# A change to a kernel

A Trainium2 kernel in raw Bass. Each change is traced through the code before it is run; then its result is given, and at the end why.

## The inputs

From the reference program:

~~~python
D_MODEL = 1024
BATCH = 1
SEQ = 512
DEPTH = 2
CHUNK = 64
Q_BLOCK = 128
EPS = 1e-6
NEG = -1e30
FOX_HEADS = 4
FOX_DIM = 64
DIFF_HEADS = 4
DIFF_QK = 64
DIFF_V = 2 * DIFF_QK
MLA_HEADS = 4
MLA_NOPE = 64
MLA_ROPE = 32
MLA_V = 64
MLA_Q_RANK = 256
MLA_KV_RANK = 128
ROPE_THETA = 10000.0
D_FF = 2816
CONV_W = 3
MIX_WIDTH = FOX_HEADS * FOX_DIM + DIFF_HEADS * DIFF_V + MLA_HEADS * MLA_V
IN_SIZES = (FOX_HEADS * FOX_DIM, FOX_HEADS * FOX_DIM, FOX_HEADS * FOX_DIM, FOX_HEADS,
            DIFF_HEADS * 2 * DIFF_QK, DIFF_HEADS * 2 * DIFF_QK, DIFF_HEADS * DIFF_V,
            MLA_Q_RANK, MLA_KV_RANK, MLA_ROPE)
IN_COLS = sum(IN_SIZES)
GRID_W = 64
CTX_LEN = 256
N_MIXERS = 4
F32 = jnp.float32
ML_HEADS = 4
ML_DK = 256
ML_DV = 512
ML_QK = ML_HEADS * ML_DK
ML_INNER = ML_HEADS * ML_DV
ML_CHUNK = 64
ML_SPLITS = (ML_QK, 2 * ML_QK, 2 * ML_QK + ML_INNER, 2 * ML_QK + 2 * ML_INNER, 2 * ML_QK + 3 * ML_INNER)
ML_PROJ = 2 * ML_QK + 3 * ML_INNER + 4 * ML_HEADS
def setup_inputs(seed=0):
    out = dict(first_inputs(seed))
    for name, value in second_inputs(seed + 1).items():
        if name != "x":
            out[name + "_2"] = value
    return out
def setup_inputs(seed=0):
    import zlib
    import numpy as np
    out = dict(_drawn_inputs(seed))
    spreads = {}
    factors = {'diff_norm_g': 3.795,
     'q_norm_g': 8.0,
     'kv_norm_g': 8.0,
     'ln2_g': 2.869,
     'conv_b': 2.844,
     'final_g': 2.731,
     'ada_b_2': 4.021,
     'norm_g_2': 8.0,
     'ml_head_g_2': 8.0,
     'at_q_g_2': 8.0,
     'at_k_g_2': 8.0,
     'at_sink_2': 8.0}
    for name, (base, spread) in spreads.items():
        noise = np.random.default_rng([zlib.crc32(name.encode()), seed]).standard_normal(out[name].shape)
        drawn = base * np.exp(spread * noise) if base else spread * noise
        out[name] = __import__('jax').numpy.asarray(drawn.astype(out[name].dtype))
    for name, factor in factors.items():
        out[name] = (out[name] * factor).astype(out[name].dtype)
    return out
~~~

## The kernel

This version passes the check below. Parts that the changes do not touch are left out, as marked.

~~~python
from contextlib import ExitStack
import math
import numpy as np
import concourse.bass as bass
from concourse import mybir
F32 = mybir.dt.float32
F32R = mybir.dt.float32r
ALU = mybir.AluOpType
ACT = mybir.ActivationFunctionType
AX_X = mybir.AxisListType.X
P = 128
D = 1024
KT = D // P
T = 512
TC = 256
TA = T + TC
NT = T // P
NA = TA // P
DEPTH = 2
EPS = 1e-6
NEG = -1e30
D_FF = 2816
FT = D_FF // P
# ... lines 24 to 39 left out
def weight_jobs():
    jobs = []
    def add(key, src, layer, k0, kn, cols):
        jobs.append((key, src, layer, k0, kn, cols))
    for l in range(DEPTH):
# ... lines 45 to 56 left out
        for part in (1, 2):
            for j in range(2):
# ... lines 59 to 66 stand in the diff
    def add_mo(f, *parts):
# ... lines 68 to 93 left out
    units, of, split = [], {}, 0
    for n, (key, src, layer, k0, kn, cols) in enumerate(jobs):
# ... lines 96 to 107 left out
    at, n = {}, 0
# ... lines 109 to 112 left out
        at[name] = n
        n += width
    return at, n
PC, NPRM = param_columns()
# ... lines 117 to 123 stand in the diff
ED, EX, MMX, ACOL, SGZ, SEL, PICK = 18432, 22016, 23808, 24576, 24800, 25568, 25664
NC, NF = 22528, 23552
ASB, ATT, ATV, AKR, AKH, AKL, AQS, APT, AZ = 0, 4096, 5504, 7040, 8576, 10112, 11648, 15744, 20864
# ... lines 127 to 133 stand in the diff
    if d == 0:
# ... lines 135 to 166 left out
def pieces_of(s):
    return PIECES[s % 16] if s < 32 else LAST_PIECES[s - 32] if s < 37 else ()
# ... lines 169 to 175 left out
def program(nc, wts, prm, tab1, tab3, xt, ct, cv, out, known):
    counts, names = {}, {}
    def tick(engine, *keys):
        counts[engine] = counts.get(engine, 0) + 1
        for k in keys:
            assert (engine, k) not in names, (engine, k)
            names[(engine, k)] = counts[engine]
        return 1
    def at(engine, *key):
        if known is None:
            return 1
        return known[(engine, key)]
    def now(engine):
        return counts[engine]
# ... lines 190 to 196 left out
    with ExitStack() as ctx:
        base = -(-nc.sbuf_base // 64) * 64
        total = SLOTS * SLOT + 2 * SPLIT_SLOTS * SLOT + 3 * KT * T + 4 * T + NPRM + 10 + 512 + ARENA
        ctx.enter_context(nc.sbuf_tensor("slab", [P, total + 16], F32))
# ... lines 201 to 214 left out
        xL = grid(place("xL", KT * T)[0], T)
        hh_t, hh_off = place("hh", KT * T, F32R)
        hl_t, hl_off = place("hl", KT * T, F32R)
        hH, hLo = grid(hh_t, T), grid(hl_t, T)
        nsq_t, nsq_off = place("norm_sq", 2 * T)
        norm_sq = grid(nsq_t, T)
        nacc_t, nacc_off = place("norm_acc", T)
        norm_acc = nacc_t[:]
        rstd = place("rstd", T)[0][:]
        norm_tmp = place("norm_tmp", 2 * T, F32, nacc_off)[0]
        prmt = place("prmt", NPRM)[0]
        ones = place("ones", P)[0]
        st = place("st", 224)[0]
# ... lines 228 to 256 left out
        ps = ctx.enter_context(nc.psum_tensor("ps", [P, 8, 512], F32))
        psf = ps[:].rearrange("p b n -> p (b n)")
        pe_done = ctx.enter_context(nc.semaphore("pe_done"))
        act_done = ctx.enter_context(nc.semaphore("act_done"))
        dve_done = ctx.enter_context(nc.semaphore("dve_done"))
# ... lines 262 to 264 left out
        prm_loaded = ctx.enter_context(nc.semaphore("prm_loaded"))
        rest_loaded = ctx.enter_context(nc.semaphore("rest_loaded"))
        x_loaded = [ctx.enter_context(nc.semaphore(f"x_loaded{i}")) for i in range(KT // 2)]
# ... lines 268 to 272 left out
        def cut(off, *shape):
            n = 1
            for s in shape:
                n *= s
            v = arena[:, off:off + n]
            if len(shape) == 2:
                v = v.rearrange("p (a b) -> p a b", b=shape[1])
            if len(shape) == 3:
                v = v.rearrange("p (a b c) -> p a b c", b=shape[1], c=shape[2])
            return v
        def col(name, i=0, n=1):
            return prmt[:, PC[name] + i:PC[name] + i + n]
        idn = col("idn", 0, P)
        conv = prmt[:, PC["conv"]:PC["conv"] + DEPTH * 8 * FT].rearrange("p (l j m) -> p l j m", l=DEPTH, j=4)
        modv = mod[:].rearrange("p (l m j) -> p l m j", l=DEPTH, j=2)
        mscv = msc[:].rearrange("p (l j m) -> p l j m", l=DEPTH, j=2)
        mx1 = st[:, 0:16]
        rs1 = st[:, 16:32]
# ... lines 291 to 296 stand in the diff
        arc = st[:, 144:160]
        nsk = st[:, 160:176]
        aqs = st[:, 176:192]
        aks = st[:, 192:216]
        qs_sets, kh_sets, kl_sets = [[place(f"{name}{n}", 2 * T, F32R, ar + o + 1024 * x)[0][:].rearrange(
            "p (a b) -> p a b", a=2) for n, o in enumerate((QKA, QKB))] for x, name in enumerate(("qs", "kh", "kl"))]
        v_sets = [cut(VA, NT, 256), cut(VB, NT, 256), cut(VA, NT, 256)]
        ob_sets = [cut(OBA, NT, 256), cut(OBA + 1024, NT, 256), cut(CB, NT, 256), cut(OBA, NT, 256)]
        cn = cut(CN, 3, T)
# ... lines 306 to 310 left out
        sbuf, ptb = cut(SBF, 4, T), cut(PTB, 3, T)
        fgx, fgt, fgs, fgc = (cut(BF, T), cut(BF + T, T), cut(BF + 2 * T, T), cut(CUM, T))
        cb = cut(CB, 4, T)
        yb = cut(YB, 3, T)
# ... lines 315 to 319 left out
        acc_t = place("acc", 2 * TA, F32, nsq_off)[0]
# ... lines 321 to 333 stand in the diff
        emr = prmt[0:36, PC["conv"]:PC["conv"] + TA]
        acol, sgz, sel = cut(ACOL, NA, 36), cut(SGZ, TA), cut(SEL, 72)
        gates = {n: cut(ED + TA * i, TA) for i, n in enumerate(["li", "lf", "f", "a", "fm", "t1", "t2"])}
        xsq = [acc[0], sgz]
# ... lines 338 to 344 left out
        atq = nsq_t[:].rearrange("p (t c) -> p t c", t=NT)
        atmp = norm_tmp[:].rearrange("p (i c) -> p i c", i=2)
        def keys_of(i):
            return [2 + j for j in range(max(0, i - 1), min(NT, i + 2))] + [0, 1]
        ada_ring = [cut(ADAW + SLOT * i, SLOT) for i in range(ADA_SLOTS)]
        crow, ada_dump = cut(CROW, 2, D), cut(ADAD, D)
        def raw(u):
            return ada_ring[turn[u] % ADA_SLOTS] if u in ada_units else wring[:, turn[u] % SLOTS, :]
        def loaded(u):
            return ada_loaded[turn[u] % ADA_SLOTS] if u in ada_units else slot_loaded[turn[u] % SLOTS]
# ... lines 355 to 369 left out
        before = {t: (order[i - 1] if i else None) for i, t in enumerate(order)}
# ... lines 371 to 373 left out
        def norm_bank(tag):
# ... lines 375 to 380 stand in the diff
        def _(sp):
            for u, (n, k0, kn, w, split) in enumerate(units_w):
                i = turn[u]
                if u in ada_units:
                    if i >= ADA_SLOTS:
                        sp.wait_ge(dve_done, at("dve", "ada", ada_units[i - ADA_SLOTS]))
                    if i % 24 < ADA_SLOTS:
                        sp.wait_ge(dve_done, at("dve", "ot", i // 24, KT - 1, 1))
                elif i >= SLOTS:
                    last = main_units[i - SLOTS]
                    if last in split_no:
# ... lines 392 to 403 stand in the diff
            sp.wait_ge(out_stored, 16 * KT)
        @block.tensor
        def _(pe):
            sems = {"act": act_done, "dve": dve_done, "pool": pool_done}
            readers = {}
            def claim(banks, *reader):
                for b in banks:
                    if b in readers and readers[b] != reader:
                        pe.wait_ge(sems[readers[b][0]], at(*readers[b]))
                    readers[b] = reader
# ... lines 414 to 418 left out
            def project(key, outs, ready=None, start=True, stop=True, claims=None):
                us = []
# ... lines 421 to 424 left out
                first, last = us[0][1], us[-1][1] + us[-1][2] - 1
# ... lines 426 to 453 left out
            def views(key):
                us = []
# ... lines 456 to 473 left out
            def lat(cols):
                return rows(cols, lambda k: hH[:, k, :], lambda k: hLo[:, k, :])
# ... lines 476 to 481 left out
            def side(i):
                return slice(128 * i, 128 * i + 128)
# ... lines 484 to 487 left out
            def stir(b, n, by=idn):
                if b in readers:
                    reader = readers.pop(b)
# ... lines 491 to 504 stand in the diff
                    pe.wait_ge(pool_done, at("pool", "acc", tag, nt - 1))
                else:
                    pe.wait_ge(act_done, at("act", "sq", tag, 0))
                b = norm_bank(tag)
                claim([b], "act", "ln", tag)
# ... lines 510 to 531 stand in the diff
                    if k0 == 0:
                        claim([b], "dve", x + "l", l, n)
                    product(ps[:, b, :], lat(slice(0, 128)), [(u, k0, kn, [r[:, k0:k0 + kn, :] for r in v])],
                            *([(x, l, n), ("used", u)] if k0 + kn == KT else []), start=k0 == 0, stop=k0 + kn == KT)
                def value_tile(j, t, b, k0=0, kn=KT):
                    us = views(("v", l, j))
# ... lines 538 to 545 left out
                    product(ps[:, b, 0:256], lat_toks(t), part, *([("v", l, j, t)] if end else []),
                            *([("used", x[0]) for x in us] if end and t == NT - 1 else []), start=k0 == 0, stop=end)
                tile_part("k", 0, 6, 0, KT)
                norm(("cq", l))
                pe.wait_ge(dve_done, at("dve", "cum", l))
# ... lines 551 to 556 stand in the diff
                    value_tile(0, t, 4 + 2 * (t % 2))
                def turn_out(k, b, *blocks):
                    claim([b], "dve", "ot", l, k, blocks[-1] // 3)
# ... lines 560 to 569 left out
                def out_part(part, m, b):
                    j, c = divmod(m, 4) if part else divmod(m, 2)
                    us = views(("wo", l, part, j))
# ... lines 573 to 676 left out
                turn_out(7, 1, 3)
# ... lines 678 to 693 stand in the diff
                        claim([b + i], "dve", "xd", l, 2 * j + i)
# ... lines 695 to 721 left out
            for k in range(KT):
                pe.wait_ge(dve_done, at("dve", "hl", ("mL", 0), k))
                u, first, _, v = query_units[k // 4]
# ... lines 725 to 748 left out
            def project_qk(h, j):
                pairs = (0, 3) if j == 0 else ((2, 0) if h else (3, 0))
                us = views(("mqk", h, j))
# ... lines 752 to 1040 left out
        def _(act):
            def split(key, part=slice(None)):
                for u in units_of[key][part]:
                    n, k0, kn, w, sn = units_w[u]
                    act.wait_ge(loaded(u), loads(u))
                    if sn >= SPLIT_SLOTS:
                        act.wait_ge(pe_done, at("pe", "used", unit_of_split[sn - SPLIT_SLOTS]))
                    nc.scalar.activation(wh[:, sn % SPLIT_SLOTS, :kn * w], raw(u)[:, :kn * w],
                                         ACT.Copy).then_inc(act_done, tick("act", ("hi", u)))
            def square(tag, m, key=None, scale=1.0):
# ... lines 1051 to 1060 left out
                sq, acc, _ = scratch(tag)
# ... lines 1062 to 1064 left out
            def high(tag, dst, j=0, tiles=None):
                _, nt, w, _ = norms[tag]
                sq = scratch(tag)[0]
                for m in tiles or range(nt):
                    act.wait_ge(dve_done, at("dve", "ht", tag, m))
                    if tag[0] in ("mC", "mL"):
                        nc.scalar.activation(dst[:, m, :], sq[:, m % 2, :w], ACT.Identity,
                                             bias=modv[:, tag[1], m, j:j + 1]).then_inc(
                            act_done, tick("act", ("hh", tag, m)))
                    else:
                        nc.scalar.activation(dst[:, m, :], sq[:, m % 2, :w], ACT.Copy).then_inc(
                            act_done, tick("act", ("hh", tag, m)))
            def root(tag):
                _, nt, w, width = norms[tag]
                act.wait_ge(pe_done, at("pe", "norm", tag))
                if before[tag]:
                    act.wait_ge(dve_done, at("dve", *last_scaled(before[tag])))
                rs = scratch(tag)[2][:, :w]
                nc.scalar.activation(rs, ps[:, norm_bank(tag), :w], ACT.Ln,
                                     bias=col("eps2" if tag == ("mL", 0) else "eps"), scale=1.0 / width).then_inc(
                    act_done, tick("act", ("ln", tag)))
                act.wait_ge(act_done, now("act"))
                nc.scalar.activation(rs, rs, ACT.Exp, scale=-0.5).then_inc(
# ... lines 1088 to 1111 stand in the diff
                        act_done, tick("act"))
                    act.wait_ge(act_done, now("act"))
                    nc.scalar.activation(fgn[:, 0:8], fgn[:, 0:8], ACT.Exp, scale=0.5).then_inc(
                        act_done, tick("act", ("fgn",)))
# ... lines 1116 to 1128 stand in the diff
                        if x == "q":
                            nc.scalar.activation(qs_sets[n % 2][r, i, :], ps[r, b, :], ACT.Copy).then_inc(
                                act_done, tick("act", *([("qh", l, n)] if i else [])))
                        else:
                            for d in (slice(0, 64), slice(64, 128)):
                                nc.scalar.activation(kh_sets[n % 2][d, i, :], ps[r, b, :], ACT.Copy).then_inc(
                                    act_done, tick("act", *([("kh", l, n)] if i and d.start else [])))
                def evacuate_v(j, t, b):
# ... lines 1137 to 1143 stand in the diff
                act.wait_ge(act_done, now("act"))
                nc.scalar.activation(fgt[0:4], fgt[0:4], ACT.Exp, scale=-1.0).then_inc(act_done, tick("act"))
# ... lines 1146 to 1181 left out
                def follow1(s):
# ... lines 1183 to 1227 left out
                    if s in splits:
                        key = splits[s]
# ... lines 1230 to 1258 left out
                split(("up", l, 0), first)
                act.wait_ge(dve_done, at("dve", "ot", l, KT - 1, 1))
                act.dma_start(crow.rearrange("p a b -> p (a b)"), cv).then_inc(crow_loaded, 16)
# ... lines 1262 to 1271 stand in the diff
                    if m == 0:
                        split(("up", l, 1), second)
# ... lines 1274 to 1285 stand in the diff
                        act.wait_ge(dve_done, at("dve", "conv", l, m - 1))
                        nc.scalar.activation(gu[:, m - 1, :], yb[:, (m - 1) % 3, :], ACT.Silu).then_inc(
                            act_done, tick("act", ("silu", l, m - 1)))
                    elif m > FT:
                        act.wait_ge(dve_done, at("dve", "gu", l, m - 1 - FT))
                        nc.scalar.activation(gu_h[:, m - 1 - FT, :], yb[:, (m - 1) % 3, :], ACT.Copy).then_inc(
# ... lines 1292 to 1302 left out
                for j in range(4):
                    for c in range(3):
# ... lines 1305 to 1312 left out
                        if last and (j, c) == (1, 0):
                            root(("mC", 0))
# ... lines 1315 to 1320 stand in the diff
                        square_both(2 * j)
# ... lines 1322 to 1345 left out
            first, second = slice(0, 1), slice(1, 2)
# ... lines 1347 to 1668 left out
        def _(dve):
            V = nc.vector
            def scaled_split(tag, gain, dst_h, dst_l, j=0):
                src, nt, w, _ = norms[tag]
                sq, _, rs = scratch(tag)
                dve.wait_ge(act_done, at("act", "rstd", tag))
                for m in range(nt + 1):
                    if m < nt:
                        if m >= 2:
                            dve.wait_ge(dve_done, at("dve", "hl", tag, m - 2))
                        V.scalar_tensor_tensor(out=sq[:, m % 2, :w], in0=src[:, m, :], scalar=gain(m),
                                               in1=rs[:, :w], op0=ALU.mult, op1=ALU.mult).then_inc(
                            dve_done, tick("dve", ("ht", tag, m)))
                    if m:
                        n = m - 1
                        dve.wait_ge(act_done, at("act", "hh", tag, n))
                        hi = dst_h[:, n, :].bitcast(F32)
                        if tag[0] in ("mC", "mL"):
                            V.scalar_tensor_tensor(out=dst_l[:, n, :], in0=sq[:, n % 2, :w],
                                                   scalar=modv[:, tag[1], n, j:j + 1], in1=hi, op0=ALU.add,
                                                   op1=ALU.subtract).then_inc(dve_done, tick("dve", ("hl", tag, n)))
# ... lines 1690 to 1695 stand in the diff
                dve.wait_ge(act_done, at("act", "rstd", tag))
                for m in range(nt):
                    xs = cn[:, 2, :] if tag[0] == "ckv" else src[:, m, :]
                    ds = cn[:, 2, :] if tag[0] == "ckv" else dst[:, m, :]
# ... lines 1700 to 1715 stand in the diff
                                col("adab", 24 * layer, 24).unsqueeze(2).to_broadcast([P, 24, 2]), ALU.add).then_inc(
                    dve_done, tick("dve", ("mod", layer)))
                dve.wait_ge(dve_done, now("dve"))
                for j in range(2):
                    V.scalar_tensor_tensor(out=mscv[:, layer, j], in0=modv[:, layer, 8:16, j], scalar=1.0,
                                           in1=col("ng", 8 * layer, 8), op0=ALU.add, op1=ALU.mult).then_inc(
# ... lines 1722 to 1729 stand in the diff
                lamv = prmt[:, PC["lam"] + 256 * l:PC["lam"] + 256 * l + 256].rearrange("p (i k d) -> p i k d", i=2, k=2)
                V.tensor_tensor(cut(LAMT, 2, 64), lamv[:, :, 0, :], lamv[:, :, 1, :], ALU.mult).then_inc(
                    dve_done, tick("dve"))
                dve.wait_ge(dve_done, now("dve"))
                V.reduce_sum(lamc[:, 0:2], cut(LAMT, 2, 64), AX_X).then_inc(dve_done, tick("dve", ("lamdot", l)))
                dve.wait_ge(act_done, at("act", "lamexp", l))
                V.tensor_tensor(lamc[:, 4:5], lamc[:, 3:4], lamc[:, 2:3], ALU.subtract).then_inc(dve_done, tick("dve"))
                dve.wait_ge(dve_done, now("dve"))
# ... lines 1738 to 1747 stand in the diff
                dve.wait_ge(tab1_loaded, 16 * (l + 1))
# ... lines 1749 to 1752 left out
                V.scalar_tensor_tensor(out=fgt[0:4], in0=fgx[0:4], scalar=0.0, in1=fgs[0:4],
                                       op0=ALU.min, op1=ALU.subtract).then_inc(dve_done, tick("dve"))
# ... lines 1755 to 1757 left out
                def low_tile(x, n, b):
                    dve.wait_ge(act_done, at("act", x + "h", l, n))
                    for i, r in enumerate((slice(0, 64), slice(64, 128))):
                        if x == "q":
                            other = slice(64 - 64 * i, 128 - 64 * i)
                            V.tensor_tensor(qs_sets[n % 2][other, i, :], ps[r, b, :],
                                            qs_sets[n % 2][r, i, :].bitcast(F32), ALU.subtract).then_inc(
                                dve_done, tick("dve", *([("ql", l, n)] if i else [])))
                        else:
                            for d in (slice(0, 64), slice(64, 128)):
# ... lines 1768 to 1775 stand in the diff
                    name = ("ot", l, k, blocks[-1] // 3)
# ... lines 1777 to 1779 left out
                    if 2 <= k < 6:
                        V.scalar_tensor_tensor(out=hLo[:, k, c], in0=ps[:, b, c], scalar=lamc[:, 6:7], in1=hi,
                                               op0=ALU.mult, op1=ALU.subtract).then_inc(dve_done, tick("dve", name))
                    else:
                        V.tensor_tensor(hLo[:, k, c], ps[:, b, c], hi, ALU.subtract).then_inc(
                            dve_done, tick("dve", name))
                def add_out(part, m, b):
                    dve.wait_ge(pe_done, at("pe", "xo", l, part, m))
                    if part:
                        dve.wait_ge(dve_done, at("dve", "xo", l, part - 1, m))
# ... lines 1790 to 1795 stand in the diff
                    if s in OT_STEPS:
                        for x, k in enumerate(OT_STEPS[s]):
# ... lines 1798 to 1817 left out
                for s in range(nu + 4):
                    if s < nu:
# ... lines 1820 to 1824 left out
                        scale = 96 ** -0.5 if kind == "mla" else 0.125
# ... lines 1826 to 1830 left out
                        V.tensor_tensor_reduce(out=sbuf[:, s % 4, 0:ke], in0=ps[:, s % 3, 0:ke], in1=bias,
                                               scale=-scale, scalar=3e38, op0=ALU.add, op1=ALU.min,
                                               accum_out=mx1[:, s % 16:s % 16 + 1]).then_inc(
# ... lines 1834 to 1874 left out
                low_out(6, 0, 3)
# ... lines 1876 to 1885 stand in the diff
                    V.scalar_tensor_tensor(out=y[:, 2:T], in0=u[:, 0:T - 2], scalar=conv[:, l, 0, m:m + 1],
                                           in1=y[:, 2:T], op0=ALU.mult, op1=ALU.add).then_inc(
                        dve_done, tick("dve", ("conv", l, m)))
                    if m >= FT:
                        dve.wait_ge(dve_done, now("dve"))
# ... lines 1891 to 1898 stand in the diff
                        dve.wait_ge(dve_done, now("dve"))
                        V.tensor_tensor(fgn[:, 8:16], mscv[:, 0, 0, 0:8], col("fin", 0, 8), ALU.mult).then_inc(
                            dve_done, tick("dve", ("fgm",)))
                        dve.wait_ge(pe_done, at("pe", "used", units_of[("dn", l, 3, 0)][-1]))
                        scaled_split(("mC", 0), lambda m: mscv[:, 0, 1, m:m + 1], hcH, hcL, 1)
# ... lines 1904 to 1909 stand in the diff
# ... lines 1910 to 1964 left out
            def add(dst, a, b):
                V.tensor_tensor(dst, a, b, ALU.add).then_inc(dve_done, tick("dve"))
# ... lines 1967 to 2243 left out
            for s in range(nu + 5):
                if s < nu:
# ... lines 2246 to 2254 left out
                    V.tensor_tensor_reduce(out=asb[:, s % 4, 0:w], in0=psf[:, lo:lo + w], in1=mask, scale=-0.125,
                                           scalar=nsk[:, h:h + 1], op0=ALU.add, op1=ALU.min,
                                           accum_out=amx[:, s % 16:s % 16 + 1]).then_inc(
# ... lines 2258 to 2300 left out
        def _(pool):
            G = nc.gpsimd
            def split(key, part=slice(None)):
                for u in units_of[key][part]:
                    n, k0, kn, w, sn = units_w[u]
                    pool.wait_ge(act_done, at("act", "hi", u))
                    pool.wait_ge(pool_done, now("pool"))
                    G.tensor_tensor(wl[:, sn % SPLIT_SLOTS, :kn * w], raw(u)[:, :kn * w],
                                    wh[:, sn % SPLIT_SLOTS, :kn * w].bitcast(F32), ALU.subtract).then_inc(
                        pool_done, tick("pool", ("lo", u)))
            def accumulate(tag, *tiles):
                _, nt, w, _ = norms[tag]
                sq, acc, _ = scratch(tag)
                for m in tiles or range(1, nt):
                    if m == 0:
                        continue
# ... lines 2317 to 2329 stand in the diff
                split(("v", l, 0))
                pool.wait_ge(dve_done, at("dve", "kr", l))
                pool.wait_ge(pool_done, now("pool"))
                G.tensor_tensor(krb[64:96, :], krb[64:96, :], krt[64:96, 0, :], ALU.add).then_inc(
# ... lines 2334 to 2534 left out
        key, src, layer, _, _, cols = jobs[n]
# ... lines 2536 to 2542 left out
        for first, count in cols:
# ... lines 2544 to 2580 left out
    xt = np.ascontiguousarray(a["x"][0].T.reshape(KT, P, T).transpose(1, 0, 2).reshape(P, KT * T))
# ... lines 2582 to 2591 left out
    wts, prm, xt, ct, cv = layout(a)
# ... lines 2593 to 2601 left out
~~~

## The check

Each version is built for the chip and then run in the instruction-level simulator with its race detector on. The run must end, and the outputs must be finite and agree with the reference within bounds. A version can fail by a data race, a semaphore race, a deadlock, NaN or inf, wrong values, a read of memory that it has not written, or a refusal by the build. The simulator fills memory that was never written with NaN and refuses most reads of bytes that still belong to an earlier tile.

## Change 1, to the kernel above

~~~diff
--- before.py
+++ after.py
@@ -59,8 +59,9 @@
                 add(("wo", l, part, j), "w_o", l, 2 + 2 * part, 2, [(512 * j, 512)])
         for j in range(FT):
             add(("up", l, j), "w_up", l, 0, KT, [(256 * j, 256)])
-            if 2 <= j <= 13:
-                add(("ada", l, j - 2), "ada_w_2", l, 0, KT, [(256 * j - 512, 256)])
+            for i, after in enumerate(ADA_JOBS):
+                if after == j:
+                    add(("ada", l, i), "ada_w_2", l, 0, KT, [(256 * i, 256)])
         for j in range(4):
             for c in range(3):
                 add(("dn", l, j, c), "w_down", l, sum(FF_CHUNKS[:c]), FF_CHUNKS[c], [(256 * j, 256)])
@@ -117,7 +118,7 @@
 HEAD = PC["conv"]
 AL, CM, MM, COS, SIN, TAB1 = 0, 2048, 2560, 3072, 3584, 4096
 QKA, QKB, VA, VB, CN, KRB, KRT = 4096, 7168, 10240, 11264, 12288, 13824, 14336
-CB, CUM, BF, SBF, PTB, OBA, LAMT = 15360, 17408, 17920, 19456, 21504, 23040, 25088
+CB, CUM, BF, SBF, PTB, OBA, LAMT, RS1 = 15360, 17408, 17920, 19456, 21504, 23040, 25088, 25216
 GUH, GUL, YB = 0, 11264, 22528
 CROW, ADAD, ADAW = 15360, 17408, 18432
 HCH, HCL, XC, HN, MQK, MV = 0, 2048, 4096, 6144, 12288, 15360
@@ -127,7 +128,8 @@
 AQ_STEPS, AZ_STEPS, AO_STEPS = (0, 1, 2, 4), (6, 8, 9, 10), (1, 2, 4, 5, 6, 8, 9, 10)
 QT_STEPS = {13: [(0, 7)], 14: [(1, 6), (2, 7)], 15: [(3, 7)]}
 TAB3 = 640 + 512 + 256
-ARENA = 25680
+ARENA = 25728
+ADA_JOBS = [min(FT - 1, (11 * i) // 6 + 2) for i in range(12)]
 def dense(s, t):
     return ED + TA * s + t if s < 2 else ED + 2 * TA + T * (s - 2) + t - TC
 def e_segments(d, s):
@@ -291,6 +293,7 @@
         rc1 = st[:, 32:48]
         dss = st[:, 48:56]
         lamc = st[:, 56:64]
+        rsc = st[:, 64:68]
         amx = st[:, 96:112]
         ars = st[:, 112:128]
         aes = st[:, 128:144]
@@ -321,13 +324,16 @@
         acc = [acc_t[:, 0:TA], acc_t[:, TA:2 * TA]]
         hsq, hrs = acc[1], acc[0]
         x_sq = cut(QKA, KT, T)
+        rs1x = cut(RS1, T)
         xct = grid(place("xct", KT * TC, F32, hh_off)[0], TC)
         def scratch(tag):
             if tag[0] == "fin":
                 return cut(NF, 2, T), cut(NF + 2 * T, T), cut(NF + 3 * T, T)
             if tag[0] == "mC":
                 return cut(NC, 2, TC), cut(NC + 2 * TC, TC), cut(NC + 3 * TC, TC)
-            return norm_sq, norm_acc, rstd
+            if tag == ("ln1", 0):
+                return x_sq, x_sq[:, 0, :], rs1x
+            return norm_sq, norm_acc, rs1x if tag[0] == "ln1" else rstd
         mxr = place("mx_rows", TA, F32R, ar + MMX)[0]
         rrr = place("rr_rows", TA, F32R, nsq_off + TA)[0]
         pick8 = place("pick8", 8, F32R, ar + PICK)[0]
@@ -375,6 +381,8 @@
             return 6 if tag[0] == "fin" else 7
         def split_norm(tag):
             return tag[0] in ("ln1", "ln2", "mC", "mL")
+        def up_bank(m):
+            return 2 + m % 4
         def last_scaled(tag):
             return ("hl" if split_norm(tag) else "h", tag, tiles_of[tag] - 1)
         @block.sync
@@ -392,12 +400,11 @@
                         sp.wait_ge(pool_done, at("pool", "lo", last))
                     else:
                         sp.wait_ge(pe_done, at("pe", "used", last))
-                if u == 0:
-                    for i in range(KT // 2):
-                        sp.dma_start(xL[:, 2 * i:2 * i + 2, :].rearrange("p k t -> p (k t)"),
-                                     xt[:, 2 * T * i:2 * T * i + 2 * T]).then_inc(x_loaded[i], 16)
+                for i in {0: [0], 1: [1, 2], 2: [3]}.get(u, []):
+                    sp.dma_start(xL[:, 2 * i:2 * i + 2, :].rearrange("p k t -> p (k t)"),
+                                 xt[:, 2 * T * i:2 * T * i + 2 * T]).then_inc(x_loaded[i], 16)
                 sp.dma_start(raw(u)[:, :kn * w], wts[u, :, :kn * w]).then_inc(loaded(u), 16)
-                if u == 1:
+                if u == 2:
                     sp.dma_start(prmt[:, HEAD:], prm[:, HEAD:]).then_inc(rest_loaded, 16)
                 if u == 4:
                     sp.dma_start(arena[:, 0:TAB1], tab1).then_inc(tab1_loaded, 16)
@@ -491,14 +498,6 @@
                     pe.wait_ge(sems[reader[0]], at(*reader))
                 for _ in range(n):
                     nc.tensor.matmul(ps[:, b, 0:128], by, by, start=True, stop=True)
-            def first_norm(tag):
-                stir(6, 20, ones[:])
-                claim([7], "act", "ln", tag)
-                for m in range(KT):
-                    pe.wait_ge(act_done, at("act", "sq", tag, m))
-                    last = nc.tensor.matmul(ps[:, 7, :], ones[:], x_sq[:, m, :], start=m == 0, stop=m == KT - 1)
-                last.then_inc(pe_done, tick("pe", ("norm", tag)))
-                stir(6, 13, ones[:])
             def norm(tag):
                 nt, w = norms[tag][1:3]
                 if nt > 1:
@@ -510,22 +509,21 @@
                 chain(ps[:, b, :w], [(ones[:], scratch(tag)[1][:, :w])], ("norm", tag))
             pe.wait_ge(pool_done, at("pool", "ones"))
             for l in range(DEPTH):
-                if l:
-                    stir(7, 10)
-                    norm(("ln1", l))
-                    stir(6, 13)
-                else:
-                    first_norm(("ln1", l))
+                if l == 0:
+                    stir(6, 24, ones[:])
                 def h_ready(k):
                     pe.wait_ge(dve_done, at("dve", "hl", ("ln1", l), k))
                 for m in range(2):
                     claim([m], "dve", "cn", l, m)
                 project(("cq", l), [(ps[:, m, :], lat(side(m)), [("cn", l, m)]) for m in range(2)], h_ready)
+                if l:
+                    norm(("ln1", l))
                 claim([2], "dve", "cn", l, 2)
                 claim([3], "dve", "kr", l)
                 project(("ckv", l), [(ps[:, 2, :], lat(slice(0, 128)), [("cn", l, 2)]),
                                      (ps[:, 3, :], lat(slice(128, 256)), [("misc", l)])])
                 if l == 0:
+                    norm(("ln1", l))
                     pe.wait_ge(rest_loaded, 16)
                 def tile_part(x, n, b, k0, kn):
                     (u, _, _, v), = views((x, l, n))
@@ -551,6 +549,11 @@
                 for h in range(4):
                     claim([h], "act", "cb", l, h)
                     chain(ps[:, h, :], [(idn[0:4, h:h + 1].to_broadcast([4, P]), fgc[0:4, :])], ("cb", l, h))
+                claim([4], "dve", "rsc", l)
+                pe.wait_ge(act_done, at("act", "rstd", ("ln1", l)))
+                for t in range(NT):
+                    last = nc.tensor.transpose(ps[:, 4, 128 * t:128 * t + 128], rs1x[:, 128 * t:128 * t + 128], idn)
+                last.then_inc(pe_done, tick("pe", ("rsc", l)))
                 tile_part("q", 0, 5, 0, KT)
                 norm(("ckv", l))
                 for t in range(NT):
@@ -678,16 +681,15 @@
                 pe.wait_ge(dve_done, at("dve", "ot", l, 7, 1))
                 for m in range(KT):
                     out_part(2, m, (2 + m) % 8)
-                stir(7, 21)
-                norm(("ln2", l))
-                stir(6, 13)
                 def h2_ready(k):
                     pe.wait_ge(dve_done, at("dve", "hl", ("ln2", l), k))
                 for j in range(FT):
                     for i in range(2):
-                        claim([(2 * j + i) % 4], "dve", "conv", l, 2 * j + i)
-                    project(("up", l, j), [(ps[:, (2 * j + i) % 4, :], lat(side(i)), [("up", l, 2 * j + i)])
+                        claim([up_bank(2 * j + i)], "dve", "conv", l, 2 * j + i)
+                    project(("up", l, j), [(ps[:, up_bank(2 * j + i), :], lat(side(i)), [("up", l, 2 * j + i)])
                                            for i in range(2)], h2_ready if j == 0 else None)
+                    if j == 0:
+                        norm(("ln2", l))
                 for j in range(4):
                     b = 2 * (j % 2)
                     for i in range(2):
@@ -1088,24 +1090,38 @@
                     act_done, tick("act", ("rstd", tag)))
             def load_exp_ln():
                 nc.scalar.preload_act_table_set("natural_log_exp_and_others")
+            def high_x(tag, *tiles):
+                for m in tiles:
+                    if tag == ("ln1", 0):
+                        act.wait_ge(x_loaded[m // 2], 16)
+                    elif tag[0] == "ln1":
+                        act.wait_ge(dve_done, at("dve", "xd", tag[1] - 1, m))
+                    else:
+                        act.wait_ge(dve_done, at("dve", "xo", tag[1], 2, m))
+                        if m >= 6:
+                            act.wait_ge(pe_done, at("pe", "xo", tag[1], 2, KT - 1))
+                    nc.scalar.activation(hH[:, m, :], xL[:, m, :], ACT.Identity,
+                                         scale=col(tag[0], 8 * tag[1] + m)).then_inc(
+                        act_done, tick("act", ("hh", tag, m)))
+            def square_x(*tiles):
+                for m in tiles:
+                    nc.scalar.activation(x_sq[:, m, :], xL[:, m, :], ACT.Square).then_inc(
+                        act_done, tick("act", ("sq", ("ln1", 0), m)))
             act.dma_start(prmt[:, 0:HEAD], prm[:, 0:HEAD]).then_inc(prm_loaded, 16)
             load_exp_ln()
             for l in range(DEPTH):
-                if l == 0:
-                    for m in range(KT):
-                        act.wait_ge(x_loaded[m // 2], 16)
-                        nc.scalar.activation(x_sq[:, m, :], xL[:, m, :], ACT.Square).then_inc(
-                            act_done, tick("act", ("sq", ("ln1", l), m)))
-                    split(("cq", l), slice(0, 1))
-                    act.wait_ge(prm_loaded, 16)
-                root(("ln1", l))
                 if l:
                     act.dma_start(arena[:, 0:TAB1], tab1).then_inc(tab1_loaded, 16)
-                    high(("ln1", l), hH)
                 else:
-                    high(("ln1", l), hH, tiles=range(0, 2))
+                    act.wait_ge(prm_loaded, 16)
+                    high_x(("ln1", l), 0, 1)
+                    split(("cq", l), slice(0, 1))
+                    high_x(("ln1", l), 2, 3, 4, 5)
                     split(("cq", l), slice(1, 2))
-                    high(("ln1", l), hH, tiles=range(2, KT))
+                    high_x(("ln1", l), 6, 7)
+                    square_x(0, 1, 2, 3)
+                    split(("ckv", l), slice(0, 1))
+                    square_x(4, 5, 6, 7)
                     nc.scalar.activation(fgn[:, 0:8], col("fin", 0, 8), ACT.Square).then_inc(act_done, tick("act"))
                     act.wait_ge(act_done, now("act"))
                     nc.scalar.activation(fgn[:, 0:8], fgn[:, 0:8], ACT.Ln, bias=col("eps")).then_inc(
@@ -1116,13 +1132,16 @@
                     act.wait_ge(rest_loaded, 16)
                 act.wait_ge(dve_done, at("dve", "lamdot", l))
                 nc.scalar.activation(lamc[:, 2:4], lamc[:, 0:2], ACT.Exp).then_inc(act_done, tick("act", ("lamexp", l)))
-                split(("ckv", l))
+                first, second = slice(0, 1), slice(1, 2)
+                if l:
+                    split(("ckv", l), first)
+                split(("ckv", l), second)
+                split(("k", l, 0))
+                root(("ln1", l))
                 square(("cq", l), 0, ("cn", l))
                 square(("cq", l), 1, ("cn", l))
-                split(("k", l, 0))
-                first, second = slice(0, 1), slice(1, 2)
                 def high_tile(x, n, b):
-                    act.wait_ge(pe_done, at("pe", x, l, n))
+                    act.wait_ge(dve_done, at("dve", x + "s", l, n))
                     if x == "k" and n >= 2:
                         act.wait_ge(pe_done, at("pe", "s", l, 8 * n - 9))
                     for i, r in enumerate((slice(0, 64), slice(64, 128))):
@@ -1137,7 +1156,10 @@
                     act.wait_ge(pe_done, at("pe", "v", l, j, t))
                     if j == 2 and t == 0:
                         act.wait_ge(pe_done, at("pe", "pv", l, 15))
-                    nc.scalar.activation(v_sets[j][:, t, :], ps[:, b, 0:256], ACT.Copy).then_inc(
+                    if j == 0 and t == 0:
+                        act.wait_ge(dve_done, at("dve", "rsc", l))
+                    nc.scalar.activation(v_sets[j][:, t, :], ps[:, b, 0:256], ACT.Identity,
+                                         scale=rsc[:, t:t + 1]).then_inc(
                         act_done, tick("act", ("v", l, j, t)))
                 act.wait_ge(dve_done, at("dve", "fx", l))
                 nc.scalar.activation(fgt[0:4], fgx[0:4], ACT.Abs).then_inc(act_done, tick("act"))
@@ -1262,10 +1284,13 @@
                 for m in range(KT):
                     if m == 4:
                         split(("up", l, 0), second)
+                    if m < 6:
+                        high_x(("ln2", l), m)
+                    elif m == 7:
+                        high_x(("ln2", l), 6, 7)
                     square(("ln2", l), m, ("xo", l, 2))
                 split(("up", l, 1), first)
                 root(("ln2", l))
-                high(("ln2", l), hH)
                 act.wait_ge(crow_loaded, 16 * (l + 1))
                 nc.scalar.activation(crow, crow, ACT.Silu).then_inc(act_done, tick("act", ("crow", l)))
                 for m in range(2 * FT + 1):
@@ -1274,12 +1299,12 @@
                     elif m % 2 == 0 and m < 2 * FT:
                         split(("up", l, m // 2 + 1) if m < 2 * FT - 2 else ("dn", l, 0, 0))
                     if m < 2 * FT:
-                        act.wait_ge(pe_done, at("pe", "up", l, m))
+                        act.wait_ge(dve_done, at("dve", "us", l, m))
                         if m - 3 >= FT:
                             act.wait_ge(pool_done, at("pool", "gul", l, m - 3 - FT))
                         elif m >= 3:
                             act.wait_ge(act_done, at("act", "silu", l, m - 3))
-                        nc.scalar.activation(yb[:, m % 3, :], ps[:, m % 4, :], ACT.Identity,
+                        nc.scalar.activation(yb[:, m % 3, :], ps[:, up_bank(m), :], ACT.Identity,
                                              scale=conv[:, l, 2, m:m + 1], bias=conv[:, l, 3, m:m + 1]).then_inc(
                             act_done, tick("act", ("y", l, m)))
                     if 1 <= m <= FT:
@@ -1315,6 +1340,7 @@
                         if last and (j, c) == (3, 1):
                             high(("mC", 0), hcH, 1)
                     if not last:
+                        high_x(("ln1", l + 1), 2 * j, 2 * j + 1)
                         square(("ln1", l + 1), 2 * j, ("xd", l))
                         square(("ln1", l + 1), 2 * j + 1, ("xd", l))
                     elif j < 3:
@@ -1690,6 +1716,14 @@
                         else:
                             V.tensor_tensor(dst_l[:, n, :], sq[:, n % 2, :w], hi, ALU.subtract).then_inc(
                                 dve_done, tick("dve", ("hl", tag, n)))
+            def low_x(tag, *tiles):
+                for m in tiles:
+                    dve.wait_ge(act_done, at("act", "hh", tag, m))
+                    V.scalar_tensor_tensor(out=hLo[:, m, :], in0=xL[:, m, :], scalar=col(tag[0], 8 * tag[1] + m),
+                                           in1=hH[:, m, :].bitcast(F32), op0=ALU.mult, op1=ALU.subtract).then_inc(
+                        dve_done, tick("dve", ("hl", tag, m)))
+            def by_root(x, rs, *key):
+                V.tensor_tensor(x, x, rs, ALU.mult).then_inc(dve_done, tick("dve", key))
             def scaled(tag, gain, dst):
                 src, nt, w, _ = norms[tag]
                 rs = scratch(tag)[2]
@@ -1700,16 +1734,15 @@
                     V.scalar_tensor_tensor(out=ds, in0=xs, scalar=gain(m), in1=rs[:, :w], op0=ALU.mult,
                                            op1=ALU.mult).then_inc(dve_done, tick("dve", ("h", tag, m)))
             dve.wait_ge(prm_loaded, 16)
-            def modulate(layer, n):
+            def modulate(layer, n, j):
                 u = ada_units[24 * layer + n]
                 dve.wait_ge(ada_loaded[turn[u] % ADA_SLOTS], loads(u))
                 if n == 0:
                     dve.wait_ge(act_done, at("act", "crow", layer))
-                for j in range(2):
-                    dve.wait_ge(dve_done, now("dve"))
-                    V.tensor_tensor_reduce(out=ada_dump, in0=raw(u), in1=crow[:, j, :], scale=1.0, scalar=0.0,
-                                           op0=ALU.mult, op1=ALU.add, accum_out=modv[:, layer, n, j:j + 1]).then_inc(
-                        dve_done, tick("dve", *([("ada", u)] if j else [])))
+                dve.wait_ge(dve_done, now("dve"))
+                V.tensor_tensor_reduce(out=ada_dump, in0=raw(u), in1=crow[:, j, :], scale=1.0, scalar=0.0,
+                                       op0=ALU.mult, op1=ALU.add, accum_out=modv[:, layer, n, j:j + 1]).then_inc(
+                    dve_done, tick("dve", *([("ada", u)] if j else [])))
             def modulation(layer):
                 dve.wait_ge(dve_done, now("dve"))
                 V.tensor_tensor(modv[:, layer], modv[:, layer],
@@ -1722,8 +1755,8 @@
                         dve_done, tick("dve", ("msc", layer, j)))
             for l in range(DEPTH):
                 lam_init = 0.8 - 0.6 * math.exp(-0.3 * l)
-                scaled_split(("ln1", l), lambda m: col("ln1", 8 * l + m), hH, hLo)
                 if l == 0:
+                    low_x(("ln1", l), *range(KT))
                     dve.wait_ge(rest_loaded, 16)
                     V.tensor_scalar(nsk, col("sink", 0, 16), -1.0, None, ALU.mult).then_inc(
                         dve_done, tick("dve", ("nsk",)))
@@ -1738,10 +1771,13 @@
                 V.tensor_scalar(lamc[:, 5:6], lamc[:, 4:5], -lam_init, None, ALU.add).then_inc(dve_done, tick("dve"))
                 V.tensor_scalar(lamc[:, 6:7], col("dn", l), 1.0 - lam_init, None, ALU.mult).then_inc(
                     dve_done, tick("dve"))
+                dve.wait_ge(act_done, at("act", "rstd", ("ln1", l)))
                 for m in range(3):
                     dve.wait_ge(pe_done, at("pe", "cn", l, m))
-                    V.tensor_copy(cn[:, m, :], ps[:, m, :]).then_inc(dve_done, tick("dve", ("cn", l, m)))
+                    V.tensor_tensor(cn[:, m, :], ps[:, m, :], rs1x, ALU.mult).then_inc(dve_done, tick("dve", ("cn", l, m)))
                 dve.wait_ge(pe_done, at("pe", "misc", l))
+                by_root(ps[:, 3, :], rs1x, "mis", l)
+                dve.wait_ge(dve_done, now("dve"))
                 V.tensor_scalar(fgx[0:4], ps[0:4, 3, :], prmt[0:4, PC["fb"] + l:PC["fb"] + l + 1], None,
                                 ALU.add).then_inc(dve_done, tick("dve", ("fx", l)))
                 cosr, sinr = cut(COS, T)[64:96], cut(SIN, T)[96:128]
@@ -1768,8 +1804,16 @@
                                 V.tensor_tensor(kl_sets[n % 2][d, i, :], ps[r, b, :],
                                                 kh_sets[n % 2][d, i, :].bitcast(F32), ALU.subtract).then_inc(
                                     dve_done, tick("dve", *([("kl", l, n)] if i and d.start else [])))
+                def scale_tile(x, n, b):
+                    dve.wait_ge(pe_done, at("pe", x, l, n))
+                    by_root(ps[:, b, :], rs1x, x + "s", l, n)
+                scale_tile("k", 0, 6)
                 low_tile("k", 0, 6)
+                dve.wait_ge(pe_done, at("pe", "rsc", l))
+                V.tensor_copy(rsc.unsqueeze(2), ps[:, 4, :].rearrange("p (t c) -> p t c", t=NT)[:, :, 0:1]).then_inc(
+                    dve_done, tick("dve", ("rsc", l)))
                 scaled(("cq", l), lambda m: col("qn", 2 * l + m), cn)
+                scale_tile("q", 0, 5)
                 low_tile("q", 0, 5)
                 scaled(("ckv", l), lambda m: col("kvn", l), cn)
                 def low_out(k, b, *blocks):
@@ -1790,6 +1834,9 @@
                     V.tensor_tensor(xL[:, m, :], ps[:, b, :], xL[:, m, :], ALU.add).then_inc(
                         dve_done, tick("dve", ("xo", l, part, m)))
                 def follow1(s):
+                    for x, n, c, m in pieces_of(s):
+                        if x != "v" and c + m == KT:
+                            scale_tile(x, 2 * (s // 16) + n, 6 if x == "k" else 7)
                     if s in LOW_STEPS:
                         x, n = LOW_STEPS[s]
                         low_tile(x, n, 6 if x == "k" else 7)
@@ -1876,10 +1923,17 @@
                 low_out(7, 1, 3)
                 for m in range(KT):
                     add_out(2, m, (2 + m) % 8)
-                scaled_split(("ln2", l), lambda m: col("ln2", 8 * l + m), hH, hLo)
+                    if 1 <= m < 7:
+                        low_x(("ln2", l), m - 1)
+                low_x(("ln2", l), 6, 7)
+                dve.wait_ge(act_done, at("act", "rstd", ("ln2", l)))
                 for m in range(2 * FT):
+                    y, u = yb[:, m % 3, :], ps[:, up_bank(m), :]
+                    dve.wait_ge(pe_done, at("pe", "up", l, m))
+                    by_root(u, rstd, "us", l, m)
+                    for x in range(12 * m // 11, 12 * (m + 1) // 11):
+                        modulate(l, x // 2, x % 2)
                     dve.wait_ge(act_done, at("act", "y", l, m))
-                    y, u = yb[:, m % 3, :], ps[:, m % 4, :]
                     V.scalar_tensor_tensor(out=y[:, 1:T], in0=u[:, 0:T - 1], scalar=conv[:, l, 1, m:m + 1],
                                            in1=y[:, 1:T], op0=ALU.mult, op1=ALU.add).then_inc(dve_done, tick("dve"))
                     dve.wait_ge(dve_done, now("dve"))
@@ -1891,8 +1945,6 @@
                         dve.wait_ge(act_done, at("act", "silu", l, m - FT))
                         V.tensor_tensor(y, y, gu[:, m - FT, :], ALU.mult).then_inc(
                             dve_done, tick("dve", ("gu", l, m - FT)))
-                    if m < 24:
-                        modulate(l, m)
                 modulation(l)
                 for m in range(KT):
                     if l == DEPTH - 1 and m == 6:
@@ -1904,6 +1956,8 @@
                     dve.wait_ge(pe_done, at("pe", "xd", l, m))
                     V.tensor_tensor(xL[:, m, :], ps[:, 4 * ((m // 2) % 2) // 2 + m % 2, :], xL[:, m, :], ALU.add
                                     ).then_inc(dve_done, tick("dve", ("xd", l, m)))
+                    if l + 1 < DEPTH and m % 2:
+                        low_x(("ln1", l + 1), m - 1, m)
             scaled_split(("mL", 0), lambda m: fgn[:, 8 + m:9 + m], hH, hLo, 0)
             dve.wait_ge(act_done, at("act", "rstd", ("fin", 0)))
             V.memset(gates["a"], 0.0).then_inc(dve_done, tick("dve"))
@@ -2317,13 +2371,18 @@
                     pool.wait_ge(act_done, at("act", "sq", tag, m))
                     if counts.get("pool"):
                         pool.wait_ge(pool_done, now("pool"))
-                    G.tensor_tensor(acc[:, :w], acc[:, :w], sq[:, m % 2, :w], ALU.add).then_inc(
+                    G.tensor_tensor(acc[:, :w], acc[:, :w], sq[:, m if tag == ("ln1", 0) else m % 2, :w], ALU.add).then_inc(
                         pool_done, tick("pool", ("acc", tag, m)))
             G.memset(ones[:], 1.0).then_inc(pool_done, tick("pool", ("ones",)))
             for l in range(DEPTH):
                 if l == 0:
                     split(("cq", l))
-                split(("ckv", l))
+                    accumulate(("ln1", l), 1, 2, 3)
+                    split(("ckv", l), slice(0, 1))
+                    accumulate(("ln1", l), 4, 5, 6, 7)
+                    split(("ckv", l), slice(1, 2))
+                else:
+                    split(("ckv", l))
                 split(("k", l, 0))
                 accumulate(("cq", l))
                 split(("q", l, 0))
~~~

### Trace

1. Hunks in order.
- `weight_jobs`: ada jobs now follow `ADA_JOBS` instead of `2 <= j <= 13`.
- Constants: `RS1` 25216, `ARENA` 25728, `ADA_JOBS`.
- `rsc` in `st[:, 64:68]`; `rs1x = cut(RS1, T)`; `scratch` gives `x_sq` and `rs1x` to ln1 of layer 0, and `rs1x` to ln1 of layer 1.
- `up_bank(m) = 2 + m % 4`.
- SP: x loads spread over u = 0, 1, 2; the rest of the parameters at u == 2.
- PE: `first_norm` removed; ln1 and ln2 norms moved after the first projection; transposes of `rs1x` into bank 4.
- ACT: `high_x`, `square_x`, moved `root` and splits; `high_tile` waits on `x + "s"`; `evacuate_v` scales by `rsc`; y waits on `"us"`.
- DVE: `low_x`, `by_root`, `scale_tile`, `rsc` copy; `modulate` takes one j and is spread over all 44 trips.
- Pool: `accumulate` for ln1 of layer 0, interleaved with splits.

2. Does `ADA_JOBS` give each job a place once? (11i)//6 + 2 for i = 0..11 gives 2, 3, 5, 7, 9, 11, 13, 14, 16, 18, 20, and min(21, 22) = 21. Twelve jobs, 24 units of 1024 elements (`in0=raw(u)` meets `crow[:, j, :]` of width D = 1024). The count agrees with `col("adab", 24 * layer, 24)`. The last load now stands behind up job 21, where it was behind 13.

3. Does `RS1` fit? LAMT 25088 plus 128 floats is 25216, and 25216 + 512 = 25728 = `ARENA`. `rsc` 64:68 lies between `lamc` (56:64) and `amx` (96:112) in the printed names; lines inside the left-out ranges are not judged. Growth is 48 floats (192 B) per partition.

4. Is the early ln1 path of layer 0 written before it is read? `high_x` waits `x_loaded[m // 2]` and ACT has waited `prm_loaded` for the gain; `low_x` waits `("hh", tag, m)`. `square_x` follows all eight `high_x` activations on the same engine, so x has been loaded. Pool's first trip (m = 1) waits `("sq", tag, 1)`, a later ACT completion than sq 0, and adds `x_sq[:, 1]` into `x_sq[:, 0]`; its last trip, m = 7, is `"acc"`, which `norm` waits for. `root` then waits `("norm", ln1)` and writes `rs1x`. The space at QKA (4096..8192) is next used by the q/k high tiles, issued after that root.

5. Is the deferred scale applied in order? For cn, DVE waits `rstd` and then `("cn", l, m)`. `by_root(ps[:, 3, :], ...)` is followed by `dve.wait_ge(dve_done, now("dve"))` before fgx reads it. Each tensor_tensor has one PSUM input and an fp32 output, which VectorE may do. For q/k tiles, ACT's high copy waits `"ks"` or `"qs"`, and `low_tile` waits the high copy. For up, `by_root` increments `"us"`, ACT's y waits on it, and DVE's convolution waits `("y", l, m)`. Thus the in-place PSUM write is complete before the shifted reads.

6. `rsc`: PE waits `rstd` before transposing; DVE waits `("rsc", l)` on PE, and `evacuate_v` at j = 0, t = 0 waits DVE's `"rsc"`. The value tiles are token-major, so a per-partition scale of rstd is the right axis. Bank 4 is released to the value tile by `claim`, whose reader is DVE `"rsc"`.

7. Do the new up banks collide with their neighbours? `out_part` uses bank (2 + m) % 8; the first up trips use 2 and 3, claimed with a wait on the add-out readers. The ln2 norm uses 7, claimed too. The down projection uses 0..3, claimed against the conv readers.

8. Can DVE stall on an ada unit that SP cannot load? At m = 0, 12·0//11 = 0 and 12·1//11 = 1, so x = 0 calls `modulate(l, 0, 0)`. Unit 0 stands behind up 2. ACT at that time has y 0 unblocked by `"us"` 0 and splits up 1 without needing DVE, so with two or more slots SP reaches unit 0. At m = 41, x = 44 needs unit 22, behind up 21, whose split ACT makes at m = 40. The ring wait for unit 23 is on unit 19 (x = 39, m = 36), needing only up 18. No cycle appears.

9. Is the arena under the ada data free for as long as it is now used? `GUH, GUL, YB = 0, 11264, 22528`: each half is FT·T = 22·512 = 11264 floats, so the low half of gu covers 11264..22528. `CROW` is 15360..17408, `ADAD` 17408..18432, and `ADAW` starts at 18432. All three lie within the low half: crow under tiles 8..11, ada_dump under 12..13, the ring from tile 14 on. The defining line of the low tensor is left out, but the constants fit exactly, and silu results written from m = 1 could not live there in the passing code, since crow was read until m = 23. What Pool writes as `("gul", l, t)` for t = m − FT is what belongs there.

10. Before: `if m < 24: modulate(l, m)` finished at m = 23, when gu tile 1 was the newest, so tile 8 (m = 30) came after it. Now at m = 30 x runs over range(32, 33), at m = 31 range(33, 34), and at m = 43 range(46, 48). DVE reads `crow` and ring slots through m = 43.

11. What orders Pool's tile 8 (onto crow at 15360) against these? Its data comes after `("gu", l, 8)` at m = 30 through ACT's high copy. DVE's trip m = 31 then issues `modulate` with crow, waiting only its own semaphore, the unit's load and PE's `"up"`; nothing there waits for Pool. Conversely, the shown Pool semaphores wait on the high copy's side; the full text of that Pool loop is left out. Could an unseen wait on `"ada"` save it? The hunks add none to the gul loop, and a wait for all units is impossible: y at m = 33 waits `at("pool", "gul", l, 8)`, while crow's last reads come at m = 43 behind y 33. So tile 8 must be written before those reads.

12. The consequence is certain on any schedule: crow's first tile is overwritten while units 17 and later still need it. Around m = 31..33 the read and Pool's write are unordered. Also, SP's loads into the ring wait on an older `"ada"`, not on Pool's gul tiles 14..21, and they are unordered with some of those tiles. Those DMAs can also overwrite finished gul tiles that the down projection needs.

13. Weighing: the stretched modulation outlives its scratch space. Unordered accesses by Pool, DVE and DMA to the same bytes come first, as a data race; wrong modulation and down-projection values would follow if the run went on. The rest of the change traces clean. The forecast is a data race.

Verdict before the run: it fails with a data race (chance of passing: 5 in 100).

### Result

The version read memory that it had not written, or went out of bounds.

~~~text
RuntimeError: Attempt to read data for sbuf tensor arena_65 (id: 23) accessed memory that's potentially conflicting with
  - gu_l_67 (line 209, 
~~~

## Trying a fix

Steps 9 to 12 found this. The cut message names `gu_l` against a read of `arena`; 209 belongs to the line of `gu_l`. The repair must finish all 48 halves by m = 30, before `("gu", l, 8)`, and load their units in step: 8/5 per trip ends at m = 29.

~~~diff
--- before.py
+++ after.py
@@ -130,5 +130,5 @@
 TAB3 = 640 + 512 + 256
 ARENA = 25728
-ADA_JOBS = [min(FT - 1, (11 * i) // 6 + 2) for i in range(12)]
+ADA_JOBS = [min(FT - 1, (5 * i) // 4 + 2) for i in range(12)]
 def dense(s, t):
     return ED + TA * s + t if s < 2 else ED + 2 * TA + T * (s - 2) + t - TC
@@ -1932,5 +1932,5 @@
                     dve.wait_ge(pe_done, at("pe", "up", l, m))
                     by_root(u, rstd, "us", l, m)
-                    for x in range(12 * m // 11, 12 * (m + 1) // 11):
+                    for x in range(min(48, 8 * m // 5), min(48, 8 * (m + 1) // 5)):
                         modulate(l, x // 2, x % 2)
                     dve.wait_ge(act_done, at("act", "y", l, m))
~~~

Every read of `crow` and the ring now stands in DVE's queue before `("gu", l, 8)`, whose completion the write onto `crow` follows. The jobs stand after up 2, 3, 4, 5, 7, 8, 9, 10, 12, 13, 14 and 15, twelve distinct places. The new risk is a DVE wait for a unit that SP cannot yet load; the lead over ACT's splits is at most one job, as before. A fault later in the program could still show. Chance of passing: 80 in 100.

The patched version passed the check.

The run confirms that both edited lines together let every check pass; neither was tried alone, and nothing was run on a chip. The patch cures the fault, giving up the spread over 44 trips for 30. "The repair must finish all 48 halves by m = 30" asks too much: `crow[:, 1, :]` lies under tiles 10 and 11, first due at m = 32. The forecast's order of Pool's write rests on a left-out loop, and the place of `gu_l` on a left-out line. Not every read of `crow` is in DVE's queue: ACT's `Silu` reads it too, but DVE waits for that at its first unit.

## Why change 1 failed

Scratch laid over another tensor may be read until that tensor takes the bytes. `CROW` = 15360 lies under tile 8 of the low half, whose product comes at m = 30; before the change, `if m < 24: modulate(l, m)` kept all modulation clear of it.

With the change, y at m = 33 waits `at("pool", "gul", l, 8)`, and DVE's trip 33 waits for that y. So x = 38 at m = 35, which reads `crow[:, 0, :]`, is certainly after the write of tile 8. Such an ordered read finds another tensor's bytes, and the check refuses it for their owner. Reads of that row at m = 32 and 33 (x = 34 and 36) may meet the tile earlier. Which read came first is not shown. By the code's own order, a chip would multiply by gu data instead of crow (not run).

The trace in hindsight. The overlap was found; the class was wrong. Step 11 showed that tile 8 "must be written before those reads", because y 33 waits on Pool. Accesses ordered that way are not a race: the later read simply finds another tensor's bytes, and the check's text says that such a read is refused. Step 13 nevertheless ranked the unordered pairs first, assuming that the race detector would speak before the ownership check, which nothing printed supports.

Step 12 also overstated two points. At m = 31, x = 33 reads `crow[:, 1, :]`, which lies under tiles 10 and 11, so it does not touch tile 8. The overwrite of `crow[:, 0, :]` before a read is certain only from x = 38, unit 19, rather than from unit 17. Its second fault, ring loads against gul tiles 14 to 21, cannot hold for the odd tiles, for example tile 21: DVE waits for the load of unit 23 at m = 43, before it issues `("gu", l, 21)`. For the even tiles the printed waits do not refute it; in the patched version every modulation read ends at m = 29, so it cannot arise. Step 12 omitted that writes to `ada_dump` could also damage tiles 12 and 13. The last sentence of step 7 holds only for banks 2 and 3: `up_bank` never gives banks 0 and 1, so no conv reader holds those two. Step 1 puts the ln1 norm after the first projection, which holds for layer 1 only: in layer 0 it stands after the second, `("ckv", l)`.

To carry over. When a change makes a loop use overlaid scratch for more trips, compute the trip at which the other owner first writes those bytes. If the waits force that write before a remaining read, that read is wrong without any race, and where the bytes then belong to another tensor, this check refuses most such reads. Uses that no wait orders against the write can be races as well, so do not assume which of the two is reported first.
